# A change to a kernel

A Trainium2 kernel in raw Bass for eight cores. Each change is traced through the code before it is run; then its result is given, and at the end why.

## The inputs

From the reference program:

~~~python
D_MODEL = 1024
BATCH = 8
SEQ = 2048
DEPTH = 1
DEC_BATCH = 128
DEC_SEQ = 4
PAST_LEN = 16384
PAGE_SIZE = 128
D_MIX = D_MODEL
HEAD_DIM = 64
D_ATTN = D_MIX // 2
N_HEADS = D_ATTN // HEAD_DIM
N_KV_HEADS = 2
N_REP = N_HEADS // N_KV_HEADS
D_KV = N_KV_HEADS * HEAD_DIM
D_SSM = D_MIX - D_ATTN
SSM_GROUP = 16
N_SSM_GROUPS = D_SSM // SSM_GROUP
SSM_STATE = 64
WINDOW = 128
BLOCK = WINDOW
NUM_BUCKETS = 32
MAX_DISTANCE = 128
D_FF = 2816
D_IN = D_ATTN + 2 * D_KV + D_SSM
RMS_EPS = 1e-6
NEG_INF = -1e30
DT_MIN = 0.001
DT_MAX = 0.1
kernel_name = 'hymba_swa_sink_s5_macaron_step'
def setup_inputs(seed: int = 0) -> dict:
    key = jax.random.key(seed)
    ks = iter(jax.random.split(key, 40))
    f32 = jnp.float32
    def nrm(shape, scale):
        return jax.random.normal(next(ks), shape, f32) * scale
    w_buf = min(WINDOW, PAST_LEN)
    L, G, P, C = DEPTH, N_SSM_GROUPS, SSM_STATE, SSM_GROUP
    inp = {}
    inp['x_prompt'] = nrm((BATCH, SEQ, D_MODEL), 1.0)
    inp['x_sample'] = nrm((DEC_BATCH, DEC_SEQ, D_MODEL), 1.0)
    inp['cache_k'] = nrm((L, DEC_BATCH, w_buf, N_KV_HEADS, HEAD_DIM), 1.0)
    inp['cache_v'] = nrm((L, DEC_BATCH, w_buf, N_KV_HEADS, HEAD_DIM), 1.0)
    inp['state_ssm_re'] = nrm((L, DEC_BATCH, G, P), 0.3)
    inp['state_ssm_im'] = nrm((L, DEC_BATCH, G, P), 0.3)
    inp['rel_bias'] = nrm((NUM_BUCKETS, N_HEADS), 0.5)
    inp['ffn1_norm'] = 1.0 + nrm((L, D_MODEL), 0.01)
    inp['ffn1_w_gate'] = nrm((L, D_MODEL, D_FF), D_MODEL ** -0.5)
    inp['ffn1_w_up'] = nrm((L, D_MODEL, D_FF), D_MODEL ** -0.5)
    inp['ffn1_w_down'] = nrm((L, D_FF, D_MODEL), D_FF ** -0.5)
    inp['mix_norm'] = 1.0 + nrm((L, D_MODEL), 0.01)
    inp['w_in'] = nrm((L, D_MODEL, D_IN), D_MODEL ** -0.5)
    inp['sinks'] = nrm((L, N_HEADS), 0.5)
    inp['log_dt'] = jax.random.uniform(next(ks), (L, G), f32, math.log(DT_MIN), math.log(DT_MAX))
    inp['a_re'] = -0.5 + nrm((L, G, P), 0.01)
    inp['a_im'] = math.pi * jnp.arange(P, dtype=f32) + nrm((L, G, P), 0.01)
    inp['b_re'] = nrm((L, G, P, C), (2.0 * C) ** -0.5)
    inp['b_im'] = nrm((L, G, P, C), (2.0 * C) ** -0.5)
    inp['c_re'] = nrm((L, G, C, P), (2.0 * P) ** -0.5)
    inp['c_im'] = nrm((L, G, C, P), (2.0 * P) ** -0.5)
    inp['d_skip'] = nrm((L, D_SSM), 0.5)
    inp['w_glu'] = nrm((L, D_SSM, D_SSM), D_SSM ** -0.5)
    inp['b_glu'] = nrm((L, D_SSM), 0.01)
    inp['w_out'] = nrm((L, D_MIX, D_MODEL), D_MIX ** -0.5)
    inp['ffn2_norm'] = 1.0 + nrm((L, D_MODEL), 0.01)
    inp['ffn2_w_gate'] = nrm((L, D_MODEL, D_FF), D_MODEL ** -0.5)
    inp['ffn2_w_up'] = nrm((L, D_MODEL, D_FF), D_MODEL ** -0.5)
    inp['ffn2_w_down'] = nrm((L, D_FF, D_MODEL), D_FF ** -0.5)
    inp['final_norm'] = 1.0 + nrm((D_MODEL,), 0.01)
    return inp
~~~

## The kernel

This version passes the check below. Parts that the changes do not touch are left out, as marked.

~~~python
import contextlib
import numpy as np
import concourse.bass as bass
import concourse.mybir as mybir
from concourse.ap import AP as _AP
from concourse.bass_utils import run_bass_kernel_spmd
F32 = mybir.dt.float32
BF16 = mybir.dt.bfloat16
I32 = mybir.dt.int32
AF = mybir.ActivationFunctionType
ALU = mybir.AluOpType
NCORES = 8
D = 1024
KC = 8
DFF = 2816
NJ = 22
NJH = 11
SEQ = 2048
NS = 64
NT = SEQ + NS
TT = [(0, 512), (512, 512), (1024, 384), (1408, 384), (1792, 320)]
BLK_TILE = [0, 0, 0, 0, 1, 1, 1, 1, 2, 2, 2, 3, 3, 3, 4, 4, 4]
HALF = [[0, 1], [2, 3, 4]]
HBASE = [0, 1024]
HLEN = [1024, 1088]
HN = 256
NXB = 8
NOWN = 5
EPS = 1e-6
NEG = -30000.0
TWO_PI = 2.0 * np.pi
GELU_K = 1.0 / 0.044715
GELU_S = float(np.sqrt(2.0 / np.pi) * 0.044715)
GATE_BANK = (0, 1, 4)
UP_BANK = (2, 3, 5)
class Sig:
    def __init__(self, sem, step):
        self.sem = sem
        self.step = step
        self.n = 0
        self.at = {}
    def __call__(self, key):
        self.n += self.step
        if self.at.setdefault(key, self.n) != self.n:
            raise ValueError("two instructions signal %r" % (key,))
        return self.sem, self.step
class Signals:
    ENGINE = ('const', 'sqa', 'sqd', 'mp', 'mhi', 'mlo', 'ms', 'ln', 'rstd', 'row', 'gate', 'up', 'silu', 'prod', 'down', 'res',
# ... lines 49 to 53 left out
    def __init__(self, nc, es):
        self.nc, self.es = nc, es
        self.every = []
        self.dmas = {}
        (self.const, self.sqa, self.sqd, self.mp, self.mhi, self.mlo, self.ms, self.ln, self.rstd, self.row, self.gate, self.up, self.silu, self.prod,
         self.down, self.res, self.proj, self.uev, self.qev, self.kev, self.vproj, self.vev, self.kvo, self.score,
         self.pexp, self.pv, self.den, self.lnd, self.rden, self.attn, self.z, self.ssm, self.xz, self.y, self.gsq,
         self.gpoly, self.gtanh, self.gel, self.turned, self.sz, self.sxb, self.supd, self.sst, self.sy, self.sgsq,
         self.sgpoly, self.sgtanh, self.sgel, self.sput, self.glu, self.glut, self.gated, self.outp, self.ssc, self.ssx,
         self.ssv, self.sden, self.slnd, self.srden, self.satt, self.setd, self.seta, self.fm, self.kin, self.clear,
         self.phase, self.sine, self.warm) = [self.add(n, 1) for n in self.ENGINE]
    def add(self, name, step):
        sig = Sig(self.es.enter_context(self.nc.semaphore("s_" + name)), step)
        self.every.append(sig)
        return sig
    def dma(self, name):
        if name not in self.dmas:
            self.dmas[name] = self.add("d_" + name, 16)
        return self.dmas[name]
    def rewind(self):
        for sig in self.every:
            sig.n = 0
class Count:
    def matmul(self, *a, **k):
        return self
# ... lines 79 to 81 left out
    def __init__(self, e):
        self.e = e
        self.counting = isinstance(e, Count)
        self.upto = {}
    def wait_ge(self, sig, key):
        if self.counting:
            return
        v = sig.at[key]
        if self.upto.get(sig, 0) < v:
            self.upto[sig] = v
            self.e.wait_ge(sig.sem, v)
    def after(self, toks):
        for sig, key in toks:
            self.wait_ge(sig, key)
class Stream:
    def __init__(self, gen, rate):
        self.gen = gen
        self.rate = rate
        self.credit = 0.0
        self.done = False
    def pump(self, us, cap=1e9):
        if self.done:
            return
        self.credit = min(self.credit + us * self.rate, cap)
        while self.credit > 0:
            try:
                c = next(self.gen)
            except StopIteration:
                self.done = True
                return
            if c is None:
                self.credit = min(self.credit, 0.0)
                return
            self.credit -= c
    def drain(self):
        while not self.done:
            self.pump(1e9)
def xb_block(pr, ydone):
    return pr >= NXB and ydone < (pr - NXB) // 4 + 1
class Mem:
    def __init__(self, nc, es):
        self.nc, self.es = nc, es
        self.dram = {}
        self.io()
        self.alloc()
    def din(self, name, shape, dt=F32):
        self.dram[name] = self.nc.dram_tensor(name, list(shape), dt, kind="ExternalInput").ap()
    def dout(self, name, shape, dt=F32):
        self.dram[name] = self.nc.dram_tensor(name, list(shape), dt, kind="ExternalOutput").ap()
    def sb(self, name, shape, dt):
        return self.es.enter_context(self.nc.sbuf_tensor(name, list(shape), dt))
    def io(self):
        self.din("xT", [128, KC * NT])
        self.din("norms", [128, 4, KC])
        for f in (1, 2):
            self.din("wgu%d" % f, [NJ, 128, 2, KC, 128])
            self.din("wd%d" % f, [2, KC, 128, NJH, 128])
        self.dout("yT", [128, KC * NT])
        self.din("win", [128, KC, 1280])
# ... lines 141 to 167 left out
        self.scr = self.nc.dram_tensor("scr_f", [8, 2, 256], F32).ap()
        self.bzd = self.nc.dram_tensor("scr_bz", [4, 32, 4, 4, 256], BF16).ap()
        self.ud = self.nc.dram_tensor("scr_u", [2, 4, 4, 32, 4, 272], BF16).ap()
        self.kd = self.nc.dram_tensor("scr_k", [4, 32, 4, 4, 32], BF16).ap()
        self.tabd = self.nc.dram_tensor("scr_tab", [8, 128, 2, 2, HN], F32).ap()
    def alloc(self):
# ... lines 174 to 176 left out
        self.hB = sb("hB_s", [128, KC * 1088], BF16)
        self.aT = sb("aT_s", [128, NJH * 1088], BF16)
        self.wf = [sb("wf%d" % i, [128, 2048], BF16) for i in range(3)]
        self.wm = sb("wm_s", [128, 2048], BF16)
# ... lines 181 to 207 left out
        self.sgt = sb("sg_s", [128, 1024], F32)
# ... lines 209 to 211 left out
        self.ps = [self.es.enter_context(nc.psum_tensor("ps%d" % i, [128, 512], F32))[:] for i in range(6)]
        y = self.es.enter_context(nc.psum_tensor("psy", [128, 1024], F32))
# ... lines 214 to 230 left out
        self.h3 = [self.hA[:, :].rearrange("p (k t) -> p k t", k=KC), self.hB[:, :].rearrange("p (k t) -> p k t", k=KC)]
        self.a3 = self.aT[:, :].rearrange("p (j t) -> p j t", j=NJH)
        at = self.aT[:, 5 * 1088:5 * 1088 + 6144]
        k3 = lambda ap: ap.rearrange("p (k n) -> p k n", k=KC)
# ... lines 235 to 240 left out
        for half in range(2):
# ... lines 242 to 256 left out
        S = self.hB[:, :].bitcast(F32)
# ... lines 258 to 261 left out
        R = self.R = self.mix[:, :].bitcast(F32)
# ... lines 263 to 293 left out
    def hs(self, kc, ti):
        hf = 0 if ti < 2 else 1
        t0, n = TT[ti]
        return self.h3[hf][:, kc, t0 - HBASE[hf]:t0 - HBASE[hf] + n]
    def as_(self, jj, ti):
        hf = 0 if ti < 2 else 1
        t0, n = TT[ti]
        return self.a3[:, jj, t0 - HBASE[hf]:t0 - HBASE[hf] + n]
    def xpart(self, ap, ti, k0, nk, o=0, n=None):
        t0, nt = TT[ti]
        n = nt if n is None else n
        return ap[:, KC * t0 + k0 * nt:KC * t0 + (k0 + nk) * nt].rearrange("p (k n) -> p k n", k=nk)[:, :, o:o + n]
    def xs(self, kc, ti, o=0, n=None):
        return self.xpart(self.xT[:, :], ti, kc, 1, o, n)[:, 0, :]
    def weight(self, buf, n):
        if buf[0] == 'ring':
            return self.wf[buf[1]][:, 0:n]
        if buf[0] == 'spare':
            return self.wm[:, 0:n]
        return self.mix[:, 1408 * buf[1]:1408 * buf[1] + n]
    def wslice(self, item):
        d = self.dram
        if item[0] == 'gu':
            return d["wgu%d" % (item[1] + 1)][item[2]].rearrange("p g k n -> p (g k n)"), 2048
        return d["wd%d" % (item[1] + 1)][item[2], item[3]].rearrange("p j n -> p (j n)"), NJH * 128
NORM_ST = (0, 2, 3, 5)
def xtok(S, st, kc, ti, o=0):
    if st == 0:
        return S.dma("x%d%d" % (ti, kc // 2 * 2 if ti == 0 else kc // 4 * 4)), 0
    return S.res, (st, kc, ti, o if st == 5 else 0)
def sqtok(S, gi, kc, ti, o=0):
    return (S.sqd if gi == 0 and ti < 2 and kc % 2 else S.sqa), (gi, kc, ti, o)
class Plan:
    def __init__(self, S, pace):
        self.S = S
        self.pace = pace
        self.steps = []
        self.bank = [[] for _ in range(8)]
        self.sg = [[], []]
        self.rt = [[], []]
        self.hfree = [[], []]
        self.ring = [[], [], []]
        self.ring_next = 0
        self.wm = [[], []]
        self.items = []
        for f, half in ((0, 0), (0, 1), (1, 0), (1, 1)):
            for h in range(2):
                self.items += [('gu', f, h * NJH + jj) for jj in range(NJH)]
                own = NOWN if (f, half, h) == (1, 1, 1) else 0
                self.items += [('d', f, h, c) for c in range(own, KC)]
        self.nxt = 0
        self.ready = []
        self.post = []
        self.y_queue = []
        self.post_slot = 0
        self.slot_no = 0
        self.ycount = 0
        self.mixed_end = None
        self.h_done = None
        self.a_done = None
        self.w_own = {}
        self.tabs_on = False
        self.samp_live = False
        self.dense = False
        self.main()
    def add(self, *step):
        self.steps.append(step)
    def wload(self, after=()):
        if self.nxt < len(self.items):
            m, i = self.nxt, self.ring_next % 3
            self.nxt += 1
            self.ring_next += 1
            self.add('wload', m, ('ring', i), self.items[m], list(self.ring[i]) + list(after))
            self.ready.append((('ring', i), (self.S.dma('wf%d' % i), m)))
    def wload_spare(self, after):
        m = self.nxt
        self.nxt += 1
        self.add('wload', m, ('spare',), self.items[m], list(after))
        self.ready.append((('spare',), (self.S.dma('spare'), m)))
    def wload_own(self, c):
        self.add('wload', 'own%d' % c, ('mix', c), ('d', 1, 1, c), [self.mixed_end])
        self.w_own[c] = (('mix', c), (self.S.dma('wl%d' % c), 'own%d' % c))
    def wfree(self, buf, tok):
        if buf[0] == 'spare':
            self.wm = [[tok], [tok]]
            return
        self.ring[buf[1]] = [tok]
        self.wload()
    def load_x(self, ti, k0, nk, after=()):
        self.add('x', ti, k0, nk, list(after))
        return self.S.dma("x%d%d" % (ti, k0)), 0
    def square(self, gi, kc, ti, eng='act', o=0, n=None):
        self.add('sq', gi, kc, ti, eng, o, TT[ti][1] if n is None else n, list(self.hfree[0 if ti < 2 else 1]))
    def squares_now(self, ti):
        for kc in range(KC):
            self.square(0, kc, ti, 'dve' if kc % 2 else 'act')
    def norm_now(self, gi, ti, bank):
        for _ in self.norm_fin(gi, ti, bank):
            pass
    def norm_fin(self, gi, ti, bank, o=0, n=None, split=False):
        S = self.S
        n = TT[ti][1] if n is None else n
        rb = (ti + (o > 0)) % 2
        if split:
            self.add('mp', gi, ti, bank, o, n, rb, self.bank[bank], self.rt[rb])
            self.bank[bank] = self.rt[rb] = [(S.ln, (gi, ti, o))]
# ... lines 400 to 408 left out
    def norm_first_b(self):
        for ti in HALF[1]:
            for kc in range(KC):
                self.square(0, kc, ti)
                yield 0.7 * TT[ti][1] / 512.0
        for i, ti in enumerate(HALF[1]):
            yield from self.norm_fin(0, ti, 6 + i % 2)
    def final_gen(self, half):
        for i, ti in enumerate(HALF[half]):
            yield None
            yield from self.final_tile(ti, 6 + i % 2, split=True)
    def final_tile(self, ti, bank, o=0, n=None, split=False):
        n = TT[ti][1] if n is None else n
        kc = 0
        for c in self.norm_fin(3, ti, bank, o, n, split):
            if c is not None:
                kc += 1
                if kc % 2 == 0:
                    self.add('y_out', ti, o, n, kc - 2)
            yield c
    def ffn(self, f, half, pre=None, last=False):
        S = self.S
        tiles = HALF[half]
        cnt = 0
        for h in range(2):
            order = [[(jj, ti)] for jj in range(NJH) for ti in tiles]
            sets = None
            if h == 0 and pre is not None:
                head = [[(0, 0), (1, 0)], [(2, 0)], [(0, 1), (1, 1)], [(2, 1)]]
                sets = [(0, 1), (2,), (0, 1), (2,)]
                order = head + order[sum(len(g) for g in head):]
            left = {jj: len(tiles) for jj in range(NJH)}
            wts = {}
            for idx, grp in enumerate(order):
                if pre is not None and h == 0 and idx in pre:
                    pre[idx]()
                for jj, ti in grp:
                    if jj not in wts:
                        wts[jj] = self.ready.pop(0)
                n = TT[ti][1]
                if sets is not None and idx < len(sets):
                    bk = sets[idx]
                else:
# ... lines 452 to 468 left out
            if h == 1:
                self.hfree[half] = [self.h_done]
            if last and h == 1:
                yield from self.down_last()
                return
            pend = []
            cnt = 0
            nb = 4 if h == 1 or pre is not None or last else 2
            st = 1 + h + 3 * f
            for c in range(KC):
                wt = self.ready.pop(0)
                for ti in tiles:
# ... lines 481 to 484 left out
                    pend = [(1 if f == 0 else 3, c, ti)] if h == 1 else []
                    yield 'd', h, NJH * TT[ti][1] / 2400.0 + 0.03
                self.a_done = (S.down, (st, c, tiles[-1], 0))
                self.wfree(wt[0], self.a_done)
            for a in pend:
                self.square(*a)
    def down(self, f, half, h, c, ti, wt, b, o=0, n=None):
        n = TT[ti][1] if n is None else n
        st = 1 + h + 3 * f
        key = (st, c, ti, o)
        self.add('down', key, (f, half, h), wt, b, n, self.bank[b])
        self.bank[b] = [(self.S.res, key)]
    def down_last(self):
# ... lines 498 to 500 left out
        for k, (ti, o, n) in enumerate(((2, 0, 384), (3, 0, 384), (4, 0, 192), (4, 192, 128))):
            pend = []
            for c in range(KC):
# ... lines 504 to 507 left out
                pend = [(3, c, ti, 'act', o, n)]
                if fin is not None:
                    fin.pump(NJH * n / 2400.0)
                yield 'd', 1, NJH * n / 2400.0
            for a in pend:
                self.square(*a)
            if fin is not None:
                fin.drain()
            fin = Stream(self.final_tile(ti, 4 + k % 2, o, n, k < 2), 1.0)
        fin.drain()
    def main(self):
        S = self.S
        self.add('start')
        tx = [self.load_x(0, 2 * p, 2) for p in range(4)]
        self.wload()
        self.wload([tx[1]])
        for p in range(2):
            self.load_x(1, 4 * p, 4, [tx[3], self.ready[0][1]])
        self.wload([xtok(S, 0, 0, 1)])
        self.wload_spare([xtok(S, 0, 4, 1)])
        self.add('hold', [xtok(S, 0, 4, 1)])
        self.add('setup_in')
        sgen = self.setup_gen()
        self.squares_now(0)
        self.norm_now(0, 0, 6)
        self.squares_now(1)
        xrest = [(ti, k0, 4) for ti in (2, 3, 4) for k0 in (0, 4)]
        setup = Stream(sgen, 0.75)
        tabs = Stream(self.tabs_gen(), 0.5)
        nrm = Stream(self.norm_first_b(), 0.8)
        tp_slots = 0
        for st, h, us in self.ffn(0, 0, pre={1: lambda: self.norm_now(0, 1, 7)}):
            self.slot_no += 1
            if self.slot_no >= 40 and self.slot_no % 3 == 0 and xrest:
                self.load_x(*xrest.pop(0), [self.h_done])
            if self.slot_no < 4:
                continue
            if not setup.done:
                setup.pump(us)
            if self.tabs_on and not tabs.done:
                tp_slots += 1
                if tp_slots > 4:
                    tabs.pump(us)
            if setup.done and tabs.done:
                nrm.pump(us)
        setup.drain()
        tabs.drain()
        nrm.drain()
        self.mixed(0, self.ffn(0, 1))
        self.mixed(1, self.ffn(1, 0))
        fin = Stream(self.final_gen(0), 0.2)
        for n, (st, h, us) in enumerate(self.ffn(1, 1, last=True)):
            self.slot_no += 1
            if n >= 4:
                fin.pump(us)
            if 68 <= n < 100 and n % 4 == 0:
                self.add('copy', (n - 68) // 4, [self.h_done])
            if n >= 60 and n % 6 == 0 and len(self.w_own) < NOWN:
                self.wload_own(len(self.w_own))
        fin.drain()
    def mixed(self, half, main):
        inp = Stream(self.inproj(half), 2.5)
        ssm = Stream(self.ssm(half), 0.85)
        att = Stream(self.attention(half), 1.0)
        tail = Stream(self.mix_tail(half), 1.0)
        samp = self.ssm_sample() if half else iter(())
        stage = None
        n = 0
        self.no_y = False
        for st, h, us in main:
            self.slot_no += 1
            if (st, h) != stage:
                if stage == ('g', 0):
                    inp.drain()
                    for _ in samp:
                        pass
                    self.flush_post()
                    self.no_y = True
                elif stage == ('d', 0):
                    att.drain()
                    if half == 1:
                        self.add('ckt_in')
                    self.no_y = False
                elif stage == ('g', 1):
                    while not ssm.done:
                        self.slot_no += 1
                        ssm.pump(4.0)
                    self.flush_post()
                stage = (st, h)
                n = 0
            n += 1
            if stage == ('g', 0):
                if n == NJH * len(HALF[1 - half]) - 5:
                    self.no_y = True
                if not inp.done:
                    if n == 10:
                        inp.drain()
                    else:
                        inp.pump(us)
                elif half == 1 or n <= NJH * len(HALF[1]) - 2:
                    ssm.pump(us)
                    next(samp, None)
            elif stage == ('d', 0):
                if us > 1.0:
                    att.pump(us)
                ssm.pump(us, cap=3.0)
            elif stage == ('g', 1):
                ssm.pump(us, cap=4.0)
            else:
                if us > 1.0:
                    tail.pump(us)
                    while self.dense:
                        tail.pump(us)
        tail.drain()
    def setup_gen(self):
        S = self.S
        for label, cost in self.pace:
            if label == 'bias_pe':
                self.add('setup', label, self.bank[7])
                self.bank[7] = [(S.setd, 'fm1')]
            elif label == 'kin_pe0':
                self.add('setup', label, self.bank[7])
                self.bank[7] = [(S.setd, 'kin')]
            elif label is not None:
                self.add('setup', label, ())
                if label == 'bias_dma':
                    self.tabs_on = True
            self.add('setup_dve')
            yield cost
    def tabs_gen(self):
        S = self.S
        self.add('phase_first')
        for it in range(8):
            self.add('phase', it)
            yield None
            for i, c in enumerate((0.8, 0.8, 0.7, 0.7)):
                self.add('sine', it, i)
                yield c
        self.add('turn')
        self.hfree[1] = [(S.dma('tabo%d' % i), it) for i, it in ((0, 6), (1, 7), (2, 5))]
        self.tabs_out = list(self.hfree[1])
    def inproj(self, half):
        S = self.S
        tiles = HALF[half]
        fr = [self.wm[0] + self.wm[1], [self.a_done]]
        for i in range(4):
            self.add('win', half, 'u%d' % i, fr[0] if i < 2 else fr[1])
        self.add('win', half, 'kv', fr[1])
# ... lines 656 to 658 left out
        for i, ti in enumerate(tiles[:2]):
            g = self.norm_fin(1, ti, 6 + i, split=True)
            next(g)
            gs.append(g)
# ... lines 663 to 668 left out
        for _ in gs[0]:
            yield 2.0
        if len(tiles) > 2:
            g = self.norm_fin(1, tiles[2], 6, split=True)
            next(g)
            gs.append(g)
# ... lines 675 to 677 left out
        def group(what, i, ti, ev):
            nonlocal cnt
            b = bk[cnt % len(bk)]
            cnt += 1
            key = (half, what, i, ti)
            self.add('proj', key, b, self.bank[b])
            self.bank[b] = [(ev, key)]
            return S.proj, key
        for i, ti in enumerate(tiles):
            if i == 1:
                bk = [4, 5, 6, 7]
            for kt in range(4):
                t_last = group('u', kt, ti, S.uev)
                if (i, kt) == (0, 1):
                    for g in gs[2:]:
                        next(g)
                        next(g)
                if i + 1 < len(tiles):
                    for _ in range(2 if kt < 3 else 3):
                        next(gs[i + 1], None)
                if ti == tiles[-1]:
                    self.add('u_out', half, kt)
                yield 1.75 * TT[ti][1] / 512.0
        for i in range(2):
            self.add('win', half, 'q%d' % (2 + i), [t_last])
        if half == 1:
            self.add('us_in', [self.a_done])
        for ti in tiles:
            group('k', 0, ti, S.kev)
            yield 1.75 * TT[ti][1] / 512.0
        for blk in (range(8) if half == 0 else range(8, 17)):
            b = bk[cnt % len(bk)]
            cnt += 1
            self.add('vproj', half, blk, b, self.bank[b])
            self.bank[b] = [(S.kvo, blk) if blk >= 15 else (S.vev, blk)]
            yield 0.5
        for r in range(4):
            for ti in tiles:
                t_last = group('q', r, ti, S.qev)
                yield 1.75 * TT[ti][1] / 512.0
        self.wm = [[t_last], [t_last]]
        self.hfree[half] = [t_last]
        if half == 1:
            self.add('kv_out')
    def attention(self, half):
        S = self.S
        pt = [list(self.sg[0]), list(self.sg[1])]
        def scores(n, s, bk=2):
            self.add('score', half, n, s, bk, [self.bank[bk], self.bank[bk + 1]], pt[s])
            self.bank[bk] = [(S.pexp, (n, s, 0))]
            self.bank[bk + 1] = [(S.pexp, (n, s, 1))]
        def pv(n):
            self.add('pv', n, self.bank[6] + self.bank[7])
            pt[0] = pt[1] = [(S.pv, n)]
        def den(n):
            self.add('den', n, self.rt[0])
            self.bank[6] = self.bank[7] = self.rt[0] = [(S.attn, n)]
        first = 8 * half
        scores(first, 0)
        scores(first, 1, 6)
        yield None
        for n in range(first + 1, first + 8):
            pv(n - 1)
            scores(n, 0)
            den(n - 1)
            yield None
            self.add('att', half, n - 1)
            scores(n, 1)
            yield None
        pv(n)
        den(n)
        self.sg = [list(pt[0]), list(pt[1])]
        yield None
        self.add('att', half, n)
    def flush_post(self):
        while self.post:
            self.step_post()
    def step_post(self):
        if self.y_queue and not (self.post or self.no_y or self.samp_live):
            self.post.append(self.y_queue.pop(0))
        for g in list(self.post):
            try:
                next(g)
            except StopIteration:
                self.post.remove(g)
    def tick(self):
        if self.slot_no != self.post_slot:
            self.post_slot = self.slot_no
            self.step_post()
    def ssm(self, half):
        S = self.S
        free = list(self.hfree[half])
        tab = [list(free), list(free)]
        xb = [list(free) for _ in range(NXB)]
        if half == 1:
            for i in range(1, 5):
                xb[i] = xb[i] + [(S.sst, 5)]
        self.add('u_in', half, 0)
        self.add('tab', half, 0, tab[0] + self.tabs_out)
        self.add('tab', half, 1, tab[1] + self.tabs_out)
        for kt in range(1, 4):
            self.add('u_in', half, kt)
        if half == 0:
            self.add('x_zero', free)
        z_next = 0
        def emit_z():
            nonlocal z_next
            pr = z_next
            z_next += 1
            self.add('z', half, pr, self.bank[4 + pr % 2])
            if pr == 15 and half == 1:
                self.add('cv_in')
        def y_gen(kt):
            yield
            self.add('y', half, kt, self.bank[6] + self.bank[7])
            for pl in range(4):
                xb[(4 * kt + pl) % NXB] = [(S.y, (half, kt, 'x'))]
            yield from self.gelu(half, kt)
        def chain(pr):
            b = pr % 2
            self.add('chain', half, pr, 0, free)
            yield 0.72
            self.add('chain', half, pr, 1, ())
            self.bank[4 + b] = [(S.ssm, (half, pr, 'q'))]
            yield 0.72
            self.add('chain', half, pr, 2, ())
            yield 0.85
            self.add('chain', half, pr, 3, ())
            yield 0.72
            self.add('chain', half, pr, 4, ())
            yield 0.72
            self.add('chain', half, pr, 5, ())
            yield 0.72
            self.add('chain', half, pr, 6, ())
            if pr + 2 < 16:
                self.add('tab', half, pr + 2, [(S.ssm, (half, pr, 'c'))] + self.tabs_out)
            yield 0.72
            self.add('chain', half, pr, 7, xb[pr % NXB])
            yield 0.85
            self.add('chain', half, pr, 8, ())
            yield 0.3
        emit_z()
        emit_z()
        yield None
        self.add('wglu', half, self.wm[0] + self.wm[1])
        zslots = []
        for pr in range(16):
            while z_next <= pr:
                if zslots and self.slot_no > zslots[0] + 1:
                    emit_z()
                    zslots.pop(0)
                    break
                yield None
                self.tick()
            i = 0
            while xb_block(pr, self.ycount - 4 * half):
                yield None
                self.tick()
            for c in chain(pr):
                i += 1
                if i == 4 and pr + 2 < 16:
                    zslots.append(self.slot_no)
                if zslots and self.slot_no > zslots[0] + 1:
                    emit_z()
                    zslots.pop(0)
                yield c
                self.tick()
            if pr % 4 == 3:
                self.y_queue.append(y_gen(pr // 4))
        while self.post or self.y_queue:
            yield None
            self.tick()
        if half == 0:
            self.add('turned')
        else:
            self.add('st_out')
    def ssm_end(self, half):
        return (self.S.turned, 5) if half == 0 else (self.S.ssm, (1, 15, 'l'))
    def gelu(self, half, kt):
        S = self.S
        self.add('gelu', half, kt, 0, self.rt[0] + self.rt[1])
        self.ycount += 1
        yield
        self.add('gelu', half, kt, 1, ())
        yield
        self.add('gelu', half, kt, 2, ())
        self.bank[6] = self.bank[7] = [(S.gel, (half, kt))]
        self.rt = [[(S.gel, (half, kt))], [(S.gel, (half, kt))]]
    def ssm_sample(self):
        S = self.S
        self.samp_live = True
        self.add('s_rot', list(self.hfree[1]))
        self.add('s_z', self.bank[6])
        yield
        self.add('s_add')
        self.bank[6] = [(S.supd, 0)]
        for kt in range(4):
            self.add('s_y', kt, self.bank[7], self.rt[0])
            yield
        self.add('s_gelu', 0)
        yield
        self.add('s_gelu', 1)
        self.bank[7] = [(S.sgel, 3)]
        self.rt[0] = [(S.sgel, 3)]
        self.samp_live = False
    def mix_tail(self, half):
        S = self.S
        tiles = HALF[half]
        fr = [self.ssm_end(half), (S.gel, (half, 3))]
        for c in range(4):
# ... lines 888 to 904 left out
        def wload(c, i):
            self.add('wo', half, c, ('wm', i), list(self.wm[i]))
            wts[c] = (('wm', i), (S.dma("wom%d" % i), (half, c)))
        wload(4, 0)
        wload(5, 1)
        def free(c):
            tok = (S.outp, (3, c, tiles[-1], 0))
            if c == 0:
                self.add('wo', half, 6, ('own', 0), [tok])
                wts[6] = (('own', 0), (S.dma("wo%d0" % half), 6))
            elif c == 4:
                self.wm[0] = [tok]
                wload(7, 0)
            elif c == 5:
                self.wm[1] = [tok]
            elif c == 7:
                self.wm[0] = [tok]
        cnt = 0
        pend = []
        for c in range(KC):
            self.dense = True
            for ti in tiles:
                b = 4 + cnt % 4
# ... lines 928 to 938 left out
        self.mixed_end = (S.outp, (3, KC - 1, tiles[-1], 0))
        self.dense = False
        yield None
        gens = []
# ... lines 943 to 951 left out
    def sample_attention(self):
        S = self.S
# ... lines 954 to 969 left out
class Program:
    def __init__(self):
        self.nc = bass.Bass("TRN2", target_bir_lowering=False)
        self.es = contextlib.ExitStack()
        self.m = Mem(self.nc, self.es)
        self.S = Signals(self.nc, self.es)
        pace = list(self.setup_dve(Lane(Count())))
        self.S.rewind()
        self.plan = Plan(self.S, pace)
# ... lines 979 to 984 left out
            def _(e):
                self.sync(Lane(e))
            @block.gpsimd
            def _(e):
                self.gpsimd(Lane(e))
            @block.tensor
            def _(e):
                self.tensor(Lane(e))
            @block.scalar
            def _(e):
                self.scalar(Lane(e))
            @block.vector
            def _(e):
                self.vector(Lane(e))
        self.es.close()
        return self.nc
    def tensor(self, en):
        S, m, e = self.S, self.m, en.e
        ps = m.ps
        for step in self.plan.steps:
            kind, a = step[0], step[1:]
            if kind == 'mp':
# ... lines 1007 to 1009 left out
                for kc in range(KC):
                    g = 32 * (kc % 4)
                    en.wait_ge(*sqtok(S, gi, kc, ti, o))
                    mm = e.matmul(ps[bank][g:g + 32, :n], m.ones[:, 0:32], m.hs(kc, ti)[:, o:o + n], start=kc < 4, stop=kc >= 4,
                                  skip_group_check=True)
                mm.then_inc(*S.mp((gi, ti, o)))
            elif kind == 'ms' and a[-1]:
                gi, ti, bank, o, n, rb, _, _, _ = a
                hl = m.rt[rb].bitcast(BF16)
                en.wait_ge(S.mhi, (gi, ti, o))
                en.wait_ge(S.mlo, (gi, ti, o))
                e.matmul(ps[bank][:, :n], m.ones[:], hl[:, 0:n], start=True, stop=False)
                e.matmul(ps[bank][:, :n], m.ones[:], hl[:, 512:512 + n], start=False, stop=True).then_inc(*S.ms((gi, ti, o)))
            elif kind == 'ms':
                gi, ti, bank, o, n, rb, had, _, _ = a
# ... lines 1025 to 1030 left out
            elif kind == 'pair':
                parts, = a
                order = [(0, kc) for kc in range(KC)] + [(1, kc) for kc in range(KC)]
                if len(parts) > 1:
                    order.sort(key=lambda x: x[1])
                for u, kc in order:
# ... lines 1037 to 1048 left out
            elif kind == 'down':
# ... lines 1050 to 1052 left out
                en.after(had)
                w3 = m.weight(buf, NJH * 128).rearrange("p (j n) -> p j n", j=NJH)
                for jj in range(NJH):
                    en.wait_ge(S.prod, (f, half, h, jj, ti))
                    mm = e.matmul(ps[b][:, :n], w3[:, jj, :], m.as_(jj, ti)[:, o:o + n], start=jj == 0, stop=jj == NJH - 1)
                mm.then_inc(*S.down(key))
            elif kind == 'proj':
# ... lines 1060 to 1080 left out
            elif kind == 'score':
# ... lines 1082 to 1087 left out
                en.after(had[1])
                corners = [(c, g) for c in range(2 if n or s else 1) for g in range(2)]
                for c, g in corners:
                    gs = slice(64 * g, 64 * g + 64)
                    if s == 0:
                        b0, nb = (2 * c, 2) if n else (1, 1)
                    else:
                        b0, nb = 2 - c, 1
                    o = 256 if s == 0 and n == 0 else 0
                    e.matmul(ps[bk + g][64 * c:64 * c + 64, o:o + 256 * nb], m.ident[gs, 64 - 64 * g:128 - 64 * g], m.bias[gs, b0:b0 + nb],
                             start=True, stop=False, skip_group_check=True)
                for r in range(4):
                    en.wait_ge(S.qev, (half, 'q', r, ti))
                for kb in (n - 1, n) if n else (0,):
                    en.wait_ge(S.kev, (half if kb >= 8 * half else 0, 'k', 0, BLK_TILE[kb]))
                def scored(c, g, key, h, o):
                    gs = slice(64 * g, 64 * g + 64)
                    return e.matmul(ps[bk + g][64 * c:64 * c + 64, o:o + 256], m.kT[gs, key:key + 64], m.q[gs, :, q0 + 64 * h:q0 + 64 * h + 64],
                                    start=False, stop=True, skip_group_check=True)
                if s == 0:
                    if n:
# ... lines 1109 to 1119 left out
            elif kind == 'pv':
# ... lines 1121 to 1128 left out
                for h in range(2) if n else (1,):
                    for den in range(2):
                        for g in range(2):
                            gs = slice(64 * g, 64 * g + 64)
                            mm = e.matmul(ps[6 + h][gs, 256 * den:256 * den + 256], m.ones1[:, :] if den else m.vtok[:, n - 1 + h, gs],
                                          m.pT[2 * h + g][:, 0:256], start=den == 0, stop=n == 0, skip_group_check=True)
                for den in range(2):
                    for h in range(2) if n else (0,):
                        hs = slice(64 * h, 64 * h + 64)
                        for g in range(2):
                            gs = slice(64 * g, 64 * g + 64)
                            mm = e.matmul(ps[6 + h][gs, 256 * den:256 * den + 256], m.ones1[hs, :] if den else m.vtok[hs, n - h, gs],
                                          m.pT[g][hs, 256:512], start=n == 0 and den == 0, stop=True, skip_group_check=True)
                mm.then_inc(*S.pv(n))
            elif kind == 'z':
# ... lines 1144 to 1148 left out
                for r in range(2):
                    mm = e.matmul(ps[4 + pr % 2][:, HN * r:HN * r + HN], m.BzU[:, kt, pl, r, :], m.ux[kt][:, pl, :],
                                  start=r == 0, stop=True, skip_group_check=True)
                mm.then_inc(*S.z((half, pr)))
            elif kind == 'y':
# ... lines 1154 to 1158 left out
                for l in range(4):
                    for r in range(2):
                        for pl in range(4):
                            pr = 4 * kt + pl
                            mm = e.matmul(m.psY[32 * pl:32 * pl + 32, l, :], m.CpR[:, pr, l, r, :], m.Xb[half][pr % NXB][:, r, 0:HN],
                                          start=l % 2 == 0 and r == 0, stop=False, skip_group_check=True)
                mm.then_inc(*S.y((half, kt, 'x')))
                for l in range(4):
                    for pl in range(4):
                        mm = e.matmul(m.psY[32 * pl:32 * pl + 32, l, :], m.Kin[:, kt, pl, l, :], m.ux[kt][:, pl, :],
                                      start=False, stop=True, skip_group_check=True)
                mm.then_inc(*S.y((half, kt, 'y')))
            elif kind == 's_z':
# ... lines 1172 to 1175 left out
                for kt in range(4):
                    for pl in range(4):
                        for r in range(2):
                            o = 128 * kt + 32 * pl + 16 * r
                            mm = e.matmul(ps[6][:, o:o + 16], m.BzU[:, kt, pl, r, :], m.uxs[:, kt, pl, :],
                                          start=o == 0, stop=True, skip_group_check=True)
                mm.then_inc(*S.sz(0))
            elif kind == 's_y':
# ... lines 1184 to 1189 left out
                for l in range(4):
                    for r in range(2):
                        for pl in range(4):
                            e.matmul(ys[32 * pl:32 * pl + 32, kt, l, :], m.CpR[:, 4 * kt + pl, l, r, :], m.XbS[:, 4 * kt + pl, r, :],
                                     start=kt == 0 and l == 0 and r == 0, stop=False, skip_group_check=True)
                for l in range(4):
                    for pl in range(4):
                        mm = e.matmul(ys[32 * pl:32 * pl + 32, kt, l, :], m.Kin[:, kt, pl, l, :], m.uxs[:, kt, pl, :],
                                      start=False, stop=True, skip_group_check=True)
                if kt == 3:
                    mm.then_inc(*S.sy(0))
            elif kind == 's_sc':
# ... lines 1202 to 1205 left out
                for g in range(2):
                    gs = slice(64 * g, 64 * g + 64)
                    en.after(had[g])
                    e.matmul(ps[4 + g][:, 0:256], m.ident[:], m.BTsc[:, g].rearrange("p b r t -> p (b r t)"), start=True, stop=False)
                    for b in range(16):
                        mm = e.matmul(ps[4 + g][:, 16 * b:16 * b + 16], m.cKT[gs, b, :], m.q[gs, :, 1024 + 4 * b:1028 + 4 * b],
                                      start=False, stop=b == 15)
                    mm.then_inc(*S.ssc(('c', g)))
            elif kind == 's_sn':
                had, _ = a
                for g in range(2):
                    gs = slice(64 * g, 64 * g + 64)
                    en.after(had[g])
                    e.matmul(ps[6 + g][0:64, 0:256], m.ident[gs, 64 - 64 * g:128 - 64 * g], m.BTsn[gs, :, :], start=True, stop=False)
                    en.wait_ge(S.kev, (1, 'k', 0, 4))
                    e.matmul(ps[6 + g][0:64, 0:256], m.kT[gs, SEQ:SEQ + 64], m.q[gs, :, 1024:1088],
                             start=False, stop=True).then_inc(*S.ssc(('n', g)))
            elif kind == 's_pv':
                o_had, d_had, _ = a
# ... lines 1225 to 1229 left out
                for g in range(2):
                    gs = slice(64 * g, 64 * g + 64)
                    e.matmul(ps[4][gs, 0:256], m.vtok[0:64, 16, gs], m.pT[2 + g][0:64, 0:256], start=True, stop=False)
                    for b in range(16):
                        e.matmul(ps[4][gs, 16 * b:16 * b + 16], m.cV[:, b, gs], m.pT[g][:, 16 * b:16 * b + 16], start=False, stop=b == 15)
                    e.matmul(ps[5][gs, 0:256], m.ones1[0:64, :], m.pT[2 + g][0:64, 0:256], start=True, stop=False)
                    mm = e.matmul(ps[5][gs, 0:256], m.ones1[:, :], m.pT[g][:, 0:256], start=False, stop=True)
                mm.then_inc(*S.ssv(0))
            elif kind == 'glu':
# ... lines 1239 to 1249 left out
            elif kind == 'outp':
# ... lines 1251 to 1257 left out
                for blk in range(17):
                    if BLK_TILE[blk] == ti and blk < 16:
                        en.wait_ge(S.attn, blk)
                    elif BLK_TILE[blk] == ti:
# ... lines 1262 to 1268 left out
            elif kind == 'setup':
                label, had = a
                if label == 'bias_pe':
                    en.wait_ge(S.dma('ssm_in'), 15)
                    en.after(had)
                    e.matmul(ps[7][0:8, 0:256], m.rb_s[0:32, 0:8], m.oh_s[0:32, :], start=True, stop=True).then_inc(*S.fm(0))
                elif label in ('kin_pe0', 'kin_pe1', 'kin_pe2', 'kin_pe3'):
                    kt = int(label[-1])
# ... lines 1277 to 1285 left out
    def scalar(self, en):
        S, m, e = self.S, self.m, en.e
        ps = m.ps
        for step in self.plan.steps:
# ... lines 1290 to 1305 left out
            elif kind == 'ms':
                gi, ti, bank, o, n, rb, _, rt_had, split = a
                rt = m.rt[rb]
                en.wait_ge(S.ms, (gi, ti, o))
                if not split:
                    en.after(rt_had)
                e.activation(out=rt[:, :n], in_=ps[bank][:, :n], func=AF.Ln, bias=m.epst[:, 0:1], scale=32.0 if split else 1.0).then_inc(*S.ln((gi, ti, o)))
# ... lines 1313 to 1340 left out
            elif kind == 'score':
                half, n, s, bk, _, p_had = a
                ks, c0, c1 = slice(0, 128 if n or s else 64), 0 if n or s else 256, 256 if s else 512
                for g in range(2):
                    en.wait_ge(S.score, (n, s, g))
# ... lines 1346 to 1400 left out
            elif kind == 'setup':
                label, _ = a
                if label in ('p_dt', 'c_dt'):
                    L = m.LP if label == 'p_dt' else m.LC
# ... lines 1405 to 1409 left out
                elif label in ('p_mag', 'c_mag'):
                    L = m.LP if label == 'p_mag' else m.LC
# ... lines 1412 to 1415 left out
                elif label in ('p_s1', 'c_s1'):
                    L = m.LP if label == 'p_s1' else m.LC
                    en.wait_ge(S.setd, label[0] + '_fr')
                    e.activation(out=L['s1'], in_=L['xi'], func=AF.Sin, scale=TWO_PI).then_inc(*S.seta(label))
                elif label in ('p_sh', 'c_sh'):
                    L = m.LP if label == 'p_sh' else m.LC
# ... lines 1422 to 1449 left out
    def vector(self, en):
        S, m, e = self.S, self.m, en.e
# ... lines 1452 to 1454 left out
        for step in self.plan.steps:
# ... lines 1456 to 1535 left out
            elif kind == 'chain':
# ... lines 1537 to 1539 left out
                C = m.tab[half][b][:, 0, :].unsqueeze(1).to_broadcast([128, 2, HN])
                T = m.tab[half][b][:, 1, :].unsqueeze(1).to_broadcast([128, 2, HN])
                P, Q, W = m.Pb[half], m.Qb[half], m.Tb[half]
# ... lines 1543 to 1667 left out
    def setup_dve(self, en):
        S, m, e = self.S, self.m, en.e
        mul, add, sub = ALU.mult, ALU.add, ALU.subtract
        at = [0]
        def done(ins, key=None):
            at[0] = at[0] + 1 if key is None else at[0]
            last[0] = (S.setd, at[0] if key is None else key)
            ins.then_inc(*S.setd(last[0][1]))
        last = [(S.dma('ssm_in'), 15)]
        def chained():
            en.wait_ge(*last[0])
        def tt(o, x, y, op, key=None):
            chained()
            done(e.tensor_tensor(out=o, in0=x, in1=y, op=op), key)
        def ts(o, x, s1, s2, op0, op1=None, key=None):
            chained()
            if op1 is None:
                done(e.tensor_scalar(out=o, in0=x, scalar1=s1, scalar2=None, op0=op0), key)
            else:
                done(e.tensor_scalar(out=o, in0=x, scalar1=s1, scalar2=s2, op0=op0, op1=op1), key)
        def stt(o, x, s, y, op0, op1, key=None):
            chained()
            done(e.scalar_tensor_tensor(out=o, in0=x, scalar=s, in1=y, op0=op0, op1=op1), key)
        def cp(o, x, key=None):
            chained()
            done(e.tensor_copy(out=o, in_=x), key)
        def fill(o, v, key=None):
            chained()
            done(e.memset(o, v), key)
        def cmul(o_r, o_i, a_r, a_i, b_r, b_i, t1, t2, c, first=None):
            tt(t1, a_r, b_r, mul)
            yield first, c
# ... lines 1700 to 1904 left out
        S, m, e = self.S, self.m, en.e
# ... lines 1906 to 1963 left out
        S, m, e = self.S, self.m, en.e
# ... lines 1965 to 2082 left out
def _build():
    return Program().build()
def _layout(inputs):
# ... lines 2086 to 2136 left out
    shared["cst_eye"] = np.ascontiguousarray(np.tile(np.eye(32, dtype=f32), (4, 1)))
# ... lines 2138 to 2141 left out
    for c in range(NCORES):
        X = np.concatenate([xp[c], xs[16 * c:16 * c + 16].reshape(NS, D)], 0)
# ... lines 2144 to 2155 left out
_NC_CACHE = {}
def _get_nc():
    if 'nc' not in _NC_CACHE:
        _NC_CACHE['nc'] = _build()
    return _NC_CACHE['nc']
def kernel(**inputs):
# ... lines 2162 to 2171 left out
    for c in range(NCORES):
        o = outs[c]
        yT = np.asarray(o["yT"])
        Y = np.concatenate([yT[:, KC * t0:KC * (t0 + n)].reshape(128, KC, n).transpose(1, 0, 2).reshape(D, n).T for t0, n in TT], 0)
# ... lines 2176 to 2187 left out
~~~

## The check

Each version is built for the chip and then run in the instruction-level simulator with its race detector on. The run must end, and the outputs must be finite and agree with the reference within bounds. A version can fail by a data race, a semaphore race, a deadlock, NaN or inf, wrong values, a read of memory that it has not written, or a refusal by the build. The simulator fills memory that was never written with NaN and refuses most reads of bytes that still belong to an earlier tile. The race detector takes semaphore waits and drains, with what follows from them, as order. Queue order serves between TensorE's matmuls and transposes, except in the row-tile case below; on another engine it does not order a compute instruction's write after an earlier compute instruction's read, whatever the distance. It also counts as data races, when nothing orders them, two engines on one PSUM bank and 32-partition quadrant, reads included; two matmuls from different row tiles of one tiling mode into one bank and quadrant; and two Pool instructions in which different Q7 cores both read or both write the same 16 partitions, the cores being counted from each operand's start partition. A wait on an engine's compute instruction covers its earlier compute instructions. Most reads of SBUF or PSUM bytes last written under another tensor's name are refused, padding included.

## Change 1, to the kernel above

~~~diff
--- before.py
+++ after.py
@@ -354,6 +354,8 @@
         self.w_own = {}
         self.tabs_on = False
         self.samp_live = False
+        self.no_z = False
+        self.z_open = 0
         self.dense = False
         self.main()
     def add(self, *step):
@@ -573,12 +575,16 @@
         samp = self.ssm_sample() if half else iter(())
         stage = None
         n = 0
-        self.no_y = False
+        self.no_y = self.no_z = False
         for st, h, us in main:
             self.slot_no += 1
             if (st, h) != stage:
                 if stage == ('g', 0):
                     inp.drain()
+                    self.no_z = True
+                    while self.z_open:
+                        self.slot_no += 1
+                        ssm.pump(4.0)
                     for _ in samp:
                         pass
                     self.flush_post()
@@ -587,7 +593,7 @@
                     att.drain()
                     if half == 1:
                         self.add('ckt_in')
-                    self.no_y = False
+                    self.no_y = self.no_z = False
                 elif stage == ('g', 1):
                     while not ssm.done:
                         self.slot_no += 1
@@ -599,18 +605,19 @@
             if stage == ('g', 0):
                 if n == NJH * len(HALF[1 - half]) - 5:
                     self.no_y = True
+                if n == NJH * len(HALF[1 - half]) - (5 if half else 6):
+                    self.no_z = True
                 if not inp.done:
                     if n == 10:
                         inp.drain()
                     else:
                         inp.pump(us)
-                elif half == 1 or n <= NJH * len(HALF[1]) - 2:
+                else:
                     ssm.pump(us)
                     next(samp, None)
             elif stage == ('d', 0):
                 if us > 1.0:
                     att.pump(us)
-                ssm.pump(us, cap=3.0)
             elif stage == ('g', 1):
                 ssm.pump(us, cap=4.0)
             else:
@@ -734,15 +741,16 @@
             self.bank[6] = self.bank[7] = self.rt[0] = [(S.attn, n)]
         first = 8 * half
         scores(first, 0)
-        scores(first, 1, 6)
+        scores(first, 1, 4)
+        yield None
         yield None
         for n in range(first + 1, first + 8):
             pv(n - 1)
             scores(n, 0)
+            scores(n, 1, 4)
             den(n - 1)
             yield None
             self.add('att', half, n - 1)
-            scores(n, 1)
             yield None
         pv(n)
         den(n)
@@ -784,6 +792,7 @@
             nonlocal z_next
             pr = z_next
             z_next += 1
+            self.z_open += 1
             self.add('z', half, pr, self.bank[4 + pr % 2])
             if pr == 15 and half == 1:
                 self.add('cv_in')
@@ -799,6 +808,7 @@
             yield 0.72
             self.add('chain', half, pr, 1, ())
             self.bank[4 + b] = [(S.ssm, (half, pr, 'q'))]
+            self.z_open -= 1
             yield 0.72
             self.add('chain', half, pr, 2, ())
             yield 0.85
@@ -823,7 +833,7 @@
         zslots = []
         for pr in range(16):
             while z_next <= pr:
-                if zslots and self.slot_no > zslots[0] + 1:
+                if zslots and self.slot_no > zslots[0] + 1 and not self.no_z:
                     emit_z()
                     zslots.pop(0)
                     break
@@ -837,7 +847,7 @@
                 i += 1
                 if i == 4 and pr + 2 < 16:
                     zslots.append(self.slot_no)
-                if zslots and self.slot_no > zslots[0] + 1:
+                if zslots and self.slot_no > zslots[0] + 1 and not self.no_z:
                     emit_z()
                     zslots.pop(0)
                 yield c
~~~

### Trace

1. Hunks in order.
 - `Plan.__init__`: adds `no_z` and `z_open`.
 - `mixed`, start and leaving ('g', 0): clears `no_z`, then sets it and pumps `ssm` until `z_open` is 0.
 - `mixed`, leaving ('d', 0): clears both flags.
 - `mixed`, body: sets `no_z` late in ('g', 0), lets half 0 pump `ssm` to the end of that stage, and drops `ssm.pump(us, cap=3.0)` from ('d', 0).
 - `attention`: `scores(.., 1)` moves to PSUM banks 4 and 5 (before: 6/7 for the first block, 2/3 later). It is issued before `den`, and the start gains one more `yield None`.
 - `emit_z` and `chain`: count `z_open` up at a z, down at chain step 1.
 - `ssm`: both delayed `emit_z` sites are gated by `no_z`.

2. Build loop `while self.z_open`: can it spin for ever? Half 0 runs `ffn(0, 1)`, with 11*3 = 33 slots in ('g', 0), and `inp` is drained at n == 10. `ssm` runs from n = 11, and z stops at n = 33-6 = 27. The slot time is in lines left out; eight gate and eight up matmuls give about 16*384/2400 = 2.56 us, times 0.85 = 2.2 credit. One chain costs 0.72*6 + 0.85*2 + 0.3 = 6.32, so about five chains are done and z reaches about 6. `xb_block` needs `pr >= NXB`, which is 8, so the open chains run without any y. In half 1, z stops at n = 17 of 22 and only about z 3 or 4 is out. The loop ends.

3. Banks 4 and 5 between z and scores. `emit_z` does not record itself in `self.bank`, so a score issued over an open z would be unordered. The transition leaves `z_open` at 0, so each z has had its chain step 1, which sets `self.bank[4 + b] = [(S.ssm, (half, pr, 'q'))]`. Scores take these as `had`, then set `pexp` tokens on 4 and 5, and a later z takes those. `no_z` holds through ('d', 0). The hand-over in both directions is closed by those tokens.

4. Row tiles in 4 and 5. The score matmuls for g use partitions `gs` (64 rows) and write `ps[bk + g]`, so each bank sees one row tile. The z matmuls that share the bank have waits on both sides. `start=True` clears bits in quadrants with no other live group. The Trainium skill's PSUM page says `first_mm` clears the whole bank over the written quadrants, and nothing is lost here.

5. Order of `scores(n, 1, 4)` before `den(n-1)`: does it make a cycle? Tensor runs pv(n-1), score(n,0), score(n,1). The last needs pexp(n-1,1), which scalar issued earlier, and exp(n,1) needs `pt[1]`, which is pv(n-1). Neither depends on den(n-1). pv(n-1) needs attn(n-2), whose steps were added an iteration before. The orders of `score` and `pexp` keys agree on both engines. No cycle.

6. The extra `yield None`. `Stream.pump` returns at each None, so one pump makes one `next`. The ('d', 0) stage pumps `att` once per slot with us > 1.0. In half 0 there are 8*3 = 24 slots (us 1.79 or 1.50), which is ample. In half 1 the main stream is `ffn(1, 0)` with tiles [0, 1]: `for c in range(KC)` times two tiles gives 16 slots, us = 11*512/2400 + 0.03 = 2.38. So exactly 16 pumps.

7. Count of `next` calls before the change, half 1, blocks 8 to 15. Call 1 does both scores(8). Calls 2 and 3 serve n = 9, and so on to calls 14 and 15 for n = 15. Call 16 does pv(15), den(15) and `self.sg = [list(pt[0]), list(pt[1])]`. Sixteen pumps fit exactly; only att(15) falls to `att.drain()`.

8. Count after the change. Call 1: scores(8). Call 2: nothing, because of the new yield. Calls 3 and 4: n = 9. Calls 15 and 16: n = 15, with call 16 doing att(14). pv(15), den(15) and the assignment of `self.sg` belong to call 17, which only `att.drain()` makes.

9. When does that drain run? `for st, h, us in main` sees a new stage only when `ffn` has yielded its first ('g', 1) slot. The printed 'd' loop yields at the end of a slot. The body of a gate/up slot is in lines left out, but the same generator shape and the stage test on the yielded value put its `add` before its yield. Thus the plan holds the first gate/up step of h = 1 before pv(15). It took its tokens from `self.sg` as it was before attention, since attention keeps its own `pt` and writes `self.sg` only at its end.

10. Do `sg` and `pT` share bytes? `alloc` is partly left out. `attention` starts from `pt = [list(self.sg[0]), list(self.sg[1])]` as the guard for exp writes into `pT`, and gives `self.sg` the pv tokens back. That exchange has a purpose only if the two names cover one memory. Sizes agree: `sg_s` is [128, 1024] F32, which is four [128, 512] BF16 tiles, pT[0..3].

11. Consequence. Scalar runs exp(15,0) and exp(15,1), which fill pT. After its part of den(14) it meets the silu of slot (jj 0, tile 0), which writes one half of `sg_s` under stale tokens from the earlier g stage. Tensor runs the gate/up pair and then pv(15), whose data come from the exps, signalled before that silu. Silu has no wait on pv(15), and no printed dependency makes pv(15) wait for silu. Tensor reads pT[0..3] while scalar may write the same bytes: an unordered write and read. Values would also spoil, since silu can land before pv(15).

12. A second loss follows. The drain overwrites `self.sg` with [(S.pv, 15)], so the token of the first slot's product read is dropped. The third slot, reusing that half, takes only the token of pv(15) and not that of the vector read of the first.

13. Other places. The dropped ssm pump in ('d', 0) is made up in ('g', 1) and in the drain `while not ssm.done`, with `no_y` and `no_z` false. `samp` in half 1 needs seven calls from n = 11 and ends by n = 17. Both are sound.

14. Weighing: bank use and build loops hold. The extra yield pushes the last pv of half 1 behind the first h = 1 gate/up slot, so the `sg_s` bytes under pT lose their order. The race detector should report that before any output is compared. The remaining doubt is the hidden slot body and the alias. Forecast: a data race.

Verdict before the run: it fails with a data race (chance of passing: 12 in 100).

### Result

The version failed with a data race.

~~~text
RaceCondition: Single-core race (core 0)
READ(sg_s) without proper synchronization with prior op WRITE(sg_s) which is Activation instruction #451, but this READ is only synchronized with Activation instructions through #450.
Prior Instruction I-11020 : ACT Activation out=[dt.float32@sg_s_set:[[1024, 128], [1, 512]]] in=[dt.float32@ps0_set:[[512, 128], [1, 512]], 0, 1, 0] func=ActivationFunctionType.Silu  update:S[s_silu]++1
Current Instruction I-6716 :  PE Matmult out=[dt.float32@psy_set:[[1024, 64], [1, 256]]] in=[dt.bfloat16@sg_s_set:[[2048, 128], [1, 256]], dt.bfloat16@mix_s_set+13696:[[14080, 128], [1, 64]]] start_tensor_calc=True stop_tensor_calc=False tile_size=(128, 64) tile_position=(0, 0) 
~~~

## Trying a fix

Steps 6 to 11 found this. ACT I-11020 is the silu from ps0 (512 columns, so half 1's `ffn(1, 0)`); PE I-6716 is a pv matmul reading pT inside `sg_s`, synchronized through #450, not #451. Half 1 needs its sixteenth pump for pv(15): drop the extra yield there.

~~~diff
--- before.py
+++ after.py
@@ -744,5 +744,6 @@
         scores(first, 1, 4)
         yield None
-        yield None
+        if half == 0:
+            yield None
         for n in range(first + 1, first + 8):
             pv(n - 1)
~~~

Half 1 again makes its sixteenth `next` inside ('d', 0), so pv(15) and the assignment of `self.sg` precede the first h = 1 gate/up step. Half 0 keeps its extra yield: it needs 17 calls and has 24 slots. Scores and z on banks 4 and 5 still exchange `pexp` and chain tokens. The risk left is a fault hidden behind this race, above all in half 1's delayed state-space work. Chance of passing: 85 in 100.

The patched version passed the check.

The run confirms that one opening yield less in half 1 suffices for this check; the patched version was not run on a chip. The patch cures the fault: `pv(15)` and `self.sg` come before the first h = 1 gate/up step is planned, so the silu takes the pv token and waits for it. The patch itself writes no new wait. It gives up the extra yield in half 1 only. The banks 4 and 5, the `no_z` gate and half 0's longer sequence stay; no run tested them alone.

## Why change 1 failed

The rule is the message's: nothing orders the read by `pv` against the silu's write of the same bytes. Before the change the silu's tokens gave that order, because `self.sg` already held `(S.pv, 15)` when the first h = 1 slot was planned.

A chip can be harmed too: the Trainium skill's overview calls unsynchronised access by parallel engines a real hazard, and the silu can replace probabilities before `pv(15)` reads them.

The trace in hindsight. The forecast was right. Steps 6 to 9 decided it: 16 pumps against 17 needed calls, so `pv(15)` falls to the drain.

Two doubts rested on left-out lines. Step 9 assumed that the gate/up slot is planned before its yield, and step 10 inferred that `pT` lies in `sg_s`. The message settles the alias, since the matmul reads `sg_s` as bfloat16, and bears out the order, since the read is not synchronized with the silu.

The run stopped before it could show whether the loss in step 12, the dropped token of the first slot, does harm; the left-out slot body may order that read in another way. The patched version does not drop the token, because half 1 assigns `self.sg` at call 16, before that slot is planned.

To carry over. When a yield is added to a generator pumped once per slot, count its calls against the slots of the shortest stage that drives it. Then check which steps fall to the drain, and whether the next stage's first slot has already taken the buffer tokens that they set.
